# A change to a kernel

A Trainium2 kernel in raw Bass. Each change is traced through the code before it is run; then its result is given, and at the end why.

## The inputs

From the reference program:

~~~python
D_MODEL = 1024
BATCH = 1
SEQ = 256
DEPTH = 1
CTX_LEN = 256
GRID_W = 64
EPS = 1e-6
N_MOD = 9
D_FF = 2816
M_HEADS = 4
M_HD = 128
M_W = M_HEADS * M_HD
CONV_W = 3
CHUNK = 128
POOL_WINDOWS = (2, 4, 8, 16)
POOL_GROUPS = len(POOL_WINDOWS)
POOL_W = 512
POOL_GW = POOL_W // POOL_GROUPS
MIX_W = M_W + POOL_W
M_COLS = 3 * M_W + 4 * M_HEADS
IN_COLS = M_COLS + POOL_W
DEPTH_2 = 2
CHUNK_2 = 64
Q_BLOCK = 128
N_BRANCHES = 3
BRANCH_WIDTH = 512
SB_HEADS = 8
SB_HEAD_DIM = BRANCH_WIDTH // SB_HEADS
CONV_CHANNELS = BRANCH_WIDTH
CONV_WIDTH = 31
GLA_HEADS = 4
GLA_KEY_DIM = BRANCH_WIDTH // 2
GLA_VALUE_DIM = BRANCH_WIDTH
GLA_HEAD_K = GLA_KEY_DIM // GLA_HEADS
GLA_HEAD_V = GLA_VALUE_DIM // GLA_HEADS
GLA_GATE_RANK = 16
GLA_GATE_TAU = 16.0
NORM_EPS = 1e-6
IN_WIDTHS = (
    BRANCH_WIDTH, BRANCH_WIDTH, BRANCH_WIDTH,
    2 * CONV_CHANNELS,
    GLA_KEY_DIM, GLA_KEY_DIM, GLA_VALUE_DIM,
    GLA_VALUE_DIM,
    GLA_GATE_RANK,
    N_BRANCHES * D_MODEL,
)
def setup_inputs(seed=0):
    out = dict(first_inputs(seed))
    for name, value in second_inputs(seed + 1).items():
        if name != "x":
            out[name + "_2"] = value
    return out
def setup_inputs(seed=0):
    import zlib
    import numpy as np
    out = dict(_drawn_inputs(seed))
    spreads = {}
    factors = {'conv_b': 3.141,
     'i_bias': 6.059,
     'head_norm': 2.898,
     'conv_ln_b_2': 5.466,
     'gla_b_alpha_2': 8.0}
    for name, (base, spread) in spreads.items():
        noise = np.random.default_rng([zlib.crc32(name.encode()), seed]).standard_normal(out[name].shape)
        drawn = base * np.exp(spread * noise) if base else spread * noise
        out[name] = __import__('jax').numpy.asarray(drawn.astype(out[name].dtype))
    for name, factor in factors.items():
        out[name] = (out[name] * factor).astype(out[name].dtype)
    return out
~~~

## The kernel

This version passes the check below. Parts that the changes do not touch are left out, as marked.

~~~python
from contextlib import ExitStack
import numpy as np
import concourse.bass as bass
from concourse import mybir
F32 = mybir.dt.float32
F32R = mybir.dt.float32r
U16 = mybir.dt.uint16
ALU = mybir.AluOpType
ACT = mybir.ActivationFunctionType
AX = mybir.AxisListType.X
D, T, FF = 1024, 256, 2816
EPS = 1e-6
# ... lines 13 to 26 left out
NCOL = _at
# ... lines 28 to 66 left out
MODS = (0, 2, 1, 3, 6, 7, 8, 9, 4, 5, 12, 13, 10, 11, 14, 15, 16, 17)
# ... lines 68 to 80 left out
class Tables:
    def __init__(self, I):
        self.I = I
        self.units, self.subs, self.spent = [], [], []
        self.bank, self.uses, self.turn = {}, [0] * 8, 0
# ... lines 86 to 89 left out
        self.slot, self.due, self.before, self.holder = [], [], [], [None] * NSPL
# ... lines 91 to 105 left out
    def place(self):
# ... lines 107 to 109 left out
        if s in self.guard:
            kind, key, due, _ = self.guard.pop(s)
# ... lines 112 to 137 left out
        bank = self.dealt.get(key, bank)
        b = self.turn % 8 if bank is None else bank
        self.bank[key] = (b, self.uses[b])
# ... lines 141 to 164 left out
    def rows(self, src, n, chunk=None):
        w = src.shape[1]
        self.unit([(slice(0, n * w), n, src.rearrange("(k p) n -> p k n", p=128))], min(1024, n * w), max(1, n * w // 1024), chunk)
    def cols(self, w, c, width):
# ... lines 169 to 175 left out
    def mod(self, nb, bank=None):
# ... lines 177 to 193 left out
    def settle(self, bank=None):
# ... lines 195 to 241 left out
    def walk(self):
        I = self.I
# ... lines 244 to 340 left out
    def beside(self, g):
# ... lines 342 to 345 left out
        if g == 3:
            self.product(("v", "c"), 2, lambda: self.cols(w, 512, 512))
            self.product(("gin", "c"), 1, lambda: self.cols(w, 1536, 128))
        if g == 4:
            self.product(("u", "c"), 2, lambda: self.cols(w, 0, 512))
# ... lines 351 to 360 left out
    def latent(self):
        w = self.I["w_in"]
        self.product(("v", "x"), 2, lambda: self.cols(w, 512, 512))
        self.product(("og",), 2, lambda: self.cols(w, 1024, 512))
# ... lines 365 to 367 left out
        self.product(("gin", "x"), 1, lambda: self.cols(w, 1536, 128))
        self.product(("u", "x"), 2, lambda: self.cols(w, 0, 512))
        self.take("gi", "x")
        self.take("gf", "x")
        self.product(("pu",), 2, lambda: self.cols(w, 1552, 512))
# ... lines 373 to 395 left out
    def mixer(self, l):
        w = self.I["w_in_2"][l]
        put = lambda name, banks, c, width: self.product((name, l), banks, lambda: self.cols(w, c, width))
# ... lines 399 to 433 left out
        self.take("var", l, bank=turn(5))
# ... lines 435 to 449 left out
class Memory:
    def __init__(self, nc, stack, I, out):
        self.nc, self.I, self.out = nc, I, out
# ... lines 453 to 457 left out
        self.free = [sem(f"bank_free{i}") for i in range(8)]
        self.dve, self.act = sem("dve_step"), sem("act_step")
        self.pair_hi, self.xt_done = sem("pair_hi_done"), sem("xt_half_done")
        self.sil_done, self.sumsq, self.rstd, self.normed, self.x_new = (sem(n) for n in (
            "silu_done", "sumsq_done", "rstd_done", "normed_done", "x_half_new"))
        self.ld_cols, self.ld_ident, self.ld_x, self.ld_ctx, self.ld_sel = (sem(f"ld_{n}") for n in ("cols", "ident", "x", "ctx", "sel"))
# ... lines 464 to 485 left out
        self.eps_set, self.head_sum, self.head_root, self.conv_root = (sem(n) for n in ("eps_set", "head_sum", "head_root", "conv_root"))
# ... lines 487 to 496 left out
    def place(self):
# ... lines 498 to 508 left out
        self.cols, o = self.at(o, "cols", [128, NCOL + 3])
# ... lines 510 to 597 left out
        self.S, o = self.at(o, "S", [128, 8, 2, 129])
# ... lines 599 to 643 left out
    def place_mixer(self, o):
# ... lines 645 to 651 left out
        self.hst2, o = self.at(o, "hst2", [128, 4, 8])
        self.gv, o = self.at(o, "gv", [128, 2, 512])
        self.uC, o = self.at(o, "uC", [128, 4, 286])
# ... lines 655 to 668 left out
class Sync:
    def __init__(self, m, e):
        for u, sources in enumerate(m.t.units):
# ... lines 672 to 690 left out
            for part, n, src in sources:
# ... lines 692 to 695 left out
                e.dma_start(dst, src).then_inc(m.raw_in[u % NRAW], 16)
# ... lines 697 to 705 left out
class Pool:
    def __init__(self, m, e):
        self.m, self.e, self.t = m, e, m.t
        self.nstat, self.nsum, self.nfloor, self.nmean, self.nconv = 8, 16, 0, 0, 0
        I, t = m.I, m.t
        bias = lambda k: I["b_mod"][0:1, MODS[k] * 512:MODS[k] * 512 + 512]
        e.wait_ge(m.dve, 1)
        for k in range(2):
            e.dma_start(m.brow[0:2, k, :], bias(k).partition_broadcast(2)).then_inc(m.ld_bmod[k], 16)
        for k in range(2, 18):
# ... lines 716 to 719 left out
            if k == 12:
                e.dma_start(m.gb[:, :], I["gate_b"]).then_inc(m.ld_gate, 16)
                e.dma_start(m.wk[:, :, :], I["w_k"].rearrange("h d e -> d h e")).then_inc(m.ld_gate, 16)
                e.wait_ge(m.normed, 12)
# ... lines 724 to 743 left out
            if k < EARLY:
                e.dma_start(m.brow[0:2, k % 2, :], bias(k).partition_broadcast(2)).then_inc(m.ld_bmod[k % 2], 16)
            else:
# ... lines 747 to 749 left out
                e.dma_start(m.brow[0:1, k % 2, :], bias(k)).then_inc(m.ld_bmod[k % 2], 16)
# ... lines 751 to 764 left out
        for l in range(2):
            for j in range(3):
# ... lines 767 to 769 left out
                if j != 1:
                    floor = self.spread()
# ... lines 772 to 815 left out
    def rooted(self, o, mean, done):
# ... lines 817 to 819 left out
        e.tensor_tensor(o, mean, m.cols[:, NCOL:NCOL + mean.shape[-1]], ALU.pow).then_inc(done, 1)
# ... lines 821 to 824 left out
    def spread(self):
        m, e = self.m, self.e
        st, fl = self.stat(), self.stat()
        self.squared()
        self.squared()
        e.tensor_scalar(st[:, 2:4], st[:, 0:2], EPS, None, ALU.add).then_inc(m.mean_done, 1)
        self.rooted(st[:, 4:6], st[:, 2:4], m.pool_rstd)
        e.tensor_scalar(fl[:, 0:2], st[:, 0:2], 4 * EPS, 4 * EPS * EPS, ALU.mult, ALU.add).then_inc(m.floor_done, 1)
        self.nfloor += 1
        return fl
    def last(self, keys, res, renorm, late=False, floor=None):
        m, e = self.m, self.e
        st = [self.stat() for _ in range(2)]
# ... lines 838 to 841 left out
        for i in range(2):
# ... lines 843 to 846 left out
            e.tensor_scalar(st[i][:, 4:5], st[i][:, 1:2], st[i][:, 0:1], EPS / res ** 2 if floor is None else floor[:, i:i + 1],
# ... lines 848 to 851 left out
    def both(self, st, res, renorm):
        m = self.m
        for i in range(2):
            self.added(st[i], EPS / res ** 2)
# ... lines 856 to 858 left out
    def normalize(self):
        s = self.stat()
        self.added(s, EPS)
        self.rooted(s[:, 3:4], s[:, 4:5], self.m.pool_rstd)
class Tensor:
# ... lines 864 to 879 left out
    def evacuated(self, *key):
        b, n = self.t.bank[key]
        self.e.wait_ge(self.m.free[b], n + 1)
# ... lines 883 to 955 left out
    def turned(self, key, half, src):
        bank, full = self.bank(*key, half)
        for c in range(4):
            k = 4 * half + c
            ins = self.e.transpose(bank[:, c * 128:c * 128 + 128], src[:, k * 128:k * 128 + 128], self.m.ident[:, :])
        ins.then_inc(full, 1)
    def shape_z(self, key, i):
        m = self.m
        for half in range(2):
            self.nn += 1
            self.e.wait_ge(m.normed, self.nn)
# ... lines 967 to 982 left out
    def own(self, s, i):
        if s in (0, 2) and self.source[i]:
            self.evacuated(*self.source[i], s // 2)
        elif s in (0, 2):
            self.e.wait_ge(self.m.xt_done, self.ready[i] - (s == 0))
# ... lines 988 to 993 left out
        bank, full = self.bank("mod", nb)
# ... lines 995 to 1028 left out
        bank, full = self.bank("mod2", nb, 0)
# ... lines 1030 to 1035 left out
    def ffn(self, f, xT, shape, ahead, lead, tail, spots):
        m, e = self.m, self.e
        hTh, hTl = m.ffn[min(f, 2)][:2]
        self.product([("up", f, 0), ("up", f, 1)], xT, 2, 4, 2, 512, self.own, lead=lead, hooks={(0, spots[0]): lambda: shape(1)})
# ... lines 1040 to 1071 left out
    def first_block(self):
# ... lines 1073 to 1077 left out
        for half in range(2):
            for i in range(2):
                e.wait_ge(m.normed, 2 * i + half + 1)
# ... lines 1081 to 1098 left out
        self.own(2, 0)
        self.own(2, 1)
# ... lines 1101 to 1121 left out
        bank, full = self.bank("kt", i)
# ... lines 1123 to 1134 left out
    def beside(self, g):
# ... lines 1136 to 1140 left out
        if g == 3:
            self.product([("v", "c")], cT, 2, 4, 2, 512, lambda s, i: self.own(s, 2 + i))
# ... lines 1143 to 1161 left out
    def latent(self):
        m, e = self.m, self.e
        xT = (m.xTh, m.xTl)
        self.product([("v", "x"), ("og",)], xT, 2, 4, 2, 512, self.own, lead=6, hooks={(0, 5): lambda: self.shape_z(("sh1", 1), 1)})
# ... lines 1166 to 1189 left out
        bank, full = self.bank("TO", "x")
# ... lines 1191 to 1201 left out
        bank, full = self.bank("AO")
# ... lines 1203 to 1229 left out
        bank, full = self.bank("AV", k)
# ... lines 1231 to 1249 left out
    def mixer(self, l):
        m, e = self.m, self.e
        xT = (m.xTh, m.xTl)
        self.product([("gate0", l), ("gate5", l)], xT, 2, 4, 2, 512, self.own, lead=8,
# ... lines 1254 to 1265 left out
        bank, full = self.bank("la", l)
# ... lines 1267 to 1271 left out
        def values(p):
            b, _ = self.t.bank["bo", l, p // 2]
# ... lines 1274 to 1293 left out
        def scores(p):
# ... lines 1295 to 1298 left out
            for i, n in ((0, 256), (1, 128)):
                for x, (bank, _) in enumerate(pair):
# ... lines 1301 to 1366 left out
        self.product([("gate4", l)], xT, 2, 4, 2, 512, self.idle, between={0: lambda: averaged(1, "var")})
# ... lines 1368 to 1401 left out
class Scalar:
    def __init__(self, m, e):
# ... lines 1404 to 1407 left out
        e.dma_start(m.cols[:, 0:NCOL], m.I["cols"]).then_inc(m.ld_cols, 16)
# ... lines 1409 to 1416 left out
    def own(self):
        self.na += 1
        self.e.wait_ge(self.m.act, self.na)
    def fill(self):
# ... lines 1421 to 1441 left out
        elif q in t.paired:
            for k in range(8):
                a = t.gains[q][0] + k
                ins = e.activation(wh[:, k, :], raw[:, k, :], ACT.Copy, scale=m.cols[:, a:a + 1])
            ins.then_inc(m.whi_done, 1)
        else:
            a, n = t.gains[q]
            for k in range(n):
                c = slice(k * width // n, (k + 1) * width // n)
                ins = e.activation(wh[:, c], raw[:, c], ACT.Copy, scale=m.cols[:, a + k:a + k + 1])
# ... lines 1452 to 1460 left out
    def stream(self, nsub, lead=0, spot=1, before=None, then=None, between={}, each=None):
        if lead:
            ahead = self.used + self.pending
            self.force(ahead + min(lead, spot + 2))
            before()
            self.force(ahead + lead)
            if then:
                then()
            for _ in range(self.pending + lead):
                self.use()
            self.pending = 0
        for u in range(lead, nsub):
            self.force(self.used + 1)
            self.use()
            if u in between:
                between[u]()
            if each:
                each()
    def filled(self, *key):
        b, n = self.t.bank[key]
        self.e.wait_ge(self.m.full[b], n + 1)
        return self.m.psum[b], self.m.free[b]
    def evacuated(self, *key):
        b, n = self.t.bank[key]
        self.e.wait_ge(self.m.free[b], n + 1)
# ... lines 1486 to 1488 left out
    def hi(self, dst, src):
        self.n.pair += 1
        self.e.activation(dst, src, ACT.Copy).then_inc(self.m.pair_hi, 1)
    def square(self, ss, src, scale=1.0):
# ... lines 1493 to 1495 left out
        self.e.activation(self.m.junk[:, 0:src.shape[-1]], src, ACT.Square, scale=scale, accum_out=ss).then_inc(self.m.sumsq, 1)
    def shift(self, key, half, j, s, xTh, i):
        m, e = self.m, self.e
        sc, sh, k = m.gcol[:, j, s, :], m.modc[:, j, 0, s, :], 4 * half
        bank, free = self.filled(*key, half)
# ... lines 1501 to 1503 left out
        for c in range(4):
            ins = e.activation(full[:, c, :], bank[:, c * 128:c * 128 + 128], ACT.Identity,
                               scale=sc[:, k + c:k + c + 1], bias=sh[:, k + c:k + c + 1])
# ... lines 1507 to 1519 left out
    def gained(self, key, i):
        for half in range(2):
            bank, _ = self.filled(*key, half)
            self.hi(self.m.xTh[:, 4 * half:4 * half + 4, i * 128:i * 128 + 128], bank[:, :].rearrange("p (c n) -> p c n", c=4))
    def normalize(self, x, z, ready=None, loaded=None):
# ... lines 1525 to 1534 left out
        for half in range(2):
            c = slice(half * 512, half * 512 + 512)
            e.activation(z[:, c], x[:, c], ACT.Copy, scale=st[:, 3:4]).then_inc(m.normed, 1)
    def renormalize(self, x, z, ready, between):
# ... lines 1539 to 1546 left out
        for half in range(2):
            c = slice(half * 512, half * 512 + 512)
            e.activation(z[:, c], x[:, c], ACT.Copy, scale=st[:, 3:4]).then_inc(m.normed, 1)
# ... lines 1550 to 1563 left out
    def words(self, f, g):
        m, e = self.m, self.e
        hTh, _, words, _, _, turned = m.hidden(f)[:6]
# ... lines 1567 to 1573 left out
    def gate(self, f, g, sil, rs=None):
        m, e = self.m, self.e
        for i in range(2):
            bank, _ = self.filled("up", f, g, i)
            if g >= 2:
                self.evacuated("up", f, g - 2, i)
            e.activation(sil[:, 2 * (g % 2) + i, :], bank[:, 0:256], ACT.Silu, scale=1.0 if rs is None else rs[:, i:i + 1]).then_inc(m.sil_done, 1)
    def ffn(self, f, scaled, renorm, ahead, lead, tail, spot, fills):
# ... lines 1582 to 1589 left out
        def scales():
            nonlocal rs
            st, _ = self.stat(), self.stat()
# ... lines 1593 to 1597 left out
        self.stream(8, lead=lead, spot=spot, before=before, then=scales if scaled else None)
# ... lines 1599 to 1611 left out
    def last(self, nsub, keys, res, renorm, ahead, tail, fills, late=False, between={}):
        m, e = self.m, self.e
        pre, weighed, new, norm, shaped, new1, norm1 = FILLS[fills]
        st = [self.stat() for _ in range(2)]
        def weigh(half, i):
            bank, _ = self.filled(*keys[half][i])
# ... lines 1618 to 1652 left out
        bank, free = self.filled("up", f, g, 0)
# ... lines 1654 to 1658 left out
    def hide_rows(self, f, g):
        m, e = self.m, self.e
        hg = m.first[3]
        for i in range(2):
            bank, _ = self.filled("up", f, g, i)
# ... lines 1664 to 1676 left out
    def first_block(self):
# ... lines 1678 to 1680 left out
        e.activation(m.sct[:, :, 0:2], m.cols[:, CV["c"]:CV["c"] + 16].rearrange("p (k s) -> p k s", s=2), ACT.Silu).then_inc(m.c_silu, 1)
        e.wait_ge(m.ld_ctx, 16)
        st = [self.stat() for _ in range(2)]
# ... lines 1684 to 1686 left out
        for i in range(2):
            self.n.rstd += 1
            e.wait_ge(m.rstd, self.n.rstd)
            for half in range(2):
                c = slice(half * 512, half * 512 + 512)
                e.activation(m.zc[:, i, c], m.xc[:, i, c], ACT.Copy, scale=st[i][:, 3:4]).then_inc(m.normed, 1)
# ... lines 1693 to 1698 left out
        self.stream(8, between={5: lambda: self.hide("c", 0)})
# ... lines 1700 to 1708 left out
        st = [self.stat() for _ in range(2)]
        for u in range(2 * NG):
            self.force(self.used + 1)
            if u == NG - 1:
                for i in range(2):
                    bank, _ = self.filled("dn", "c", 0, 0, i)
# ... lines 1715 to 1718 left out
        def post(i):
            bank, _ = self.filled("dn", "c", 0, 1, i)
# ... lines 1721 to 1736 left out
    def log_gates(self, part, R):
# ... lines 1738 to 1742 left out
        self.own()
        e.activation(t1, t1, ACT.Exp, scale=-1.0).then_inc(m.act, 1)
        self.own()
        e.activation(t1, t1, ACT.Ln, bias=1.0).then_inc(m.lf_log, 1)
    def context_gates(self):
        m, e = self.m, self.e
        e.wait_ge(m.po_dve, 1)
        for c in range(2):
            cs = slice(c * 128, c * 128 + 128)
            ins = e.activation(m.Rc[:, 1, cs], m.Rc[:, 5, cs], ACT.Exp, bias=m.mst[:, 5 + c:6 + c])
# ... lines 1753 to 1758 left out
    def keys(self, tiles, kt):
        for n, i in enumerate(tiles):
            bank, free = self.filled("kt", i)
            self.e.activation(kt[:, n, :], bank[:, :], ACT.Copy, scale=float(128) ** -0.5).then_inc(free, 1)
# ... lines 1763 to 1778 left out
    def latent(self):
        m, e = self.m, self.e
        self.stream(8, lead=6, spot=5, before=lambda: self.shape(("sh1", 1), 1, 0, m.xTh))
# ... lines 1782 to 1788 left out
        self.stream(4, between={0: lambda: self.log_gates("x", m.Rx), 1: self.latent_conv, 3: self.decays})
# ... lines 1790 to 1793 left out
        for h in range(4):
            bank, _ = self.filled("qk", h)
# ... lines 1796 to 1807 left out
        for k in range(8):
            row = k // 4 * 32 + k % 4
            bank, _ = self.filled("E", k)
            if k >= 4:
                self.filled("AV", k - 4)
            for i in range(2):
                ins = e.activation(m.E[:, k % 4, i * 128:i * 128 + 128], bank[:, i * 128:i * 128 + 128], ACT.Exp, bias=m.Cx[:, i, row:row + 1])
# ... lines 1815 to 1827 left out
        for h in range(2):
            bank, _ = self.filled("ho", "ml", h)
            self.hi(m.xTh[:, 2 * h:2 * h + 2, :].rearrange("p c n -> p (c n)"), bank[:, :])
        self.force(self.used + 6)
    def attended(self, k):
        m, e = self.m, self.e
        bank, free = self.filled("AV", k)
        e.wait_ge(m.den_done, k + 1)
        for i in range(2):
            ins = e.activation(m.fullb[:, i, k * 128:k * 128 + 128], bank[:, i * 256:i * 256 + 128], ACT.Copy, scale=m.den[:, k, 2 + i:3 + i])
        ins.then_inc(free, 1)
    def decays(self):
# ... lines 1840 to 1844 left out
        e.activation(m.PO[:, 3, :], m.PO[:, 3, :], ACT.Exp, scale=-1.0)
        for c in range(2):
            cs = slice(c * 128, c * 128 + 128)
            e.activation(m.PO[:, 1, cs], cm[:, cs], ACT.Exp, scale=-1.0, bias=m.mst[:, 2 + c:3 + c])
            ins = e.activation(m.PO[:, 5, cs], w[:, cs], ACT.Exp, bias=m.mst[:, 7 + c:8 + c])
# ... lines 1850 to 1855 left out
    def mixer(self, l):
# ... lines 1857 to 1859 left out
        def evac(o, func, *key, scale=1.0, cols=slice(0, 512)):
            bank, free = self.filled(*key)
            e.activation(o, bank[:, cols], func, scale=scale).then_inc(free, 1)
        self.stream(8, lead=8, spot=7, before=before)
# ... lines 1864 to 1869 left out
            evac(m.sg[:, 2 * i:2 * i + 2, :].rearrange("p c n -> p (c n)"), ACT.Sigmoid, "cg", l, i)
        self.stream(4)
        for name, o, scale in (("sq", m.qT, 64.0 ** -0.5), ("sk", m.kT, 1.0)):
            self.stream(4)
            for i in range(2):
                evac(o[:, 2 * i:2 * i + 2, :].rearrange("p c n -> p (c n)"), ACT.Copy, name, l, i, scale=scale)
        self.stream(4)
        for i in range(2):
            evac(m.sv[:, i, :], ACT.Copy, "sv", l, i)
        self.stream(1)
        self.stream(2)
        evac(m.gq[:, :, :].rearrange("p c n -> p (c n)"), ACT.Copy, "gq", l, 0, scale=64.0 ** -0.5)
        self.stream(4)
        for i in range(2):
            e.wait_ge(m.gv_done, 2 * l + i + 1)
            evac(m.gr[:, i, 0:256], ACT.Silu, "gvr", l, i, cols=slice(256, 512))
        self.stream(2)
        for i in range(2):
            evac(m.gr[:, i, 256:512], ACT.Silu, "gr", l, i, cols=slice(0, 256))
        e.preload_act_table_set("natural_log_exp_and_others")
        l1 = m.l1[:, :, :].rearrange("p t n -> p (t n)")
        bank, _ = self.filled("la", l)
        e.activation(l1, bank[:, :], ACT.Abs).then_inc(m.act, 1)
        self.own()
        e.activation(l1, l1, ACT.Exp, scale=-1.0).then_inc(m.act, 1)
        self.own()
        e.activation(l1, l1, ACT.Ln, bias=1.0).then_inc(m.la_ln, 1)
        step = [0]
        def values(h):
            if h % 4 == 3:
                bank, _ = self.filled("bo", l, h // 4)
                hp = h // 2
                self.hi(m.bT[0][0][:, hp - 1:hp + 1, :].rearrange("p c n -> p (c n)"), bank[:, :])
        def sticks(h):
            e.wait_ge(m.stick_mm, 8 * l + h + 1)
            b, n = self.t.bank["sc", l, h]
            e.activation(m.ex[:, h % 3, :], m.psum[b][:, 0:384], ACT.Exp).then_inc(m.free[b], 1)
        def scores(h):
            bank, _ = self.filled("sc", l, h)
            x = m.ex[:, h % 3, :]
            if h in (5, 6):
                self.filled("bo", l, 0)
            elif h >= 3:
                e.wait_ge(m.value_mm, 2 * l + 1 + (h == 7))
            e.activation(x, bank[:, 0:384], ACT.Abs).then_inc(m.act, 1)
            self.own()
            e.activation(x, x, ACT.Exp, scale=-1.0).then_inc(m.act, 1)
            self.own()
            e.activation(x, x, ACT.Ln, bias=1.0).then_inc(m.ln_done, 1)
        def each():
            n = step[0]
            step[0] += 1
            if 2 <= n < 10:
                values(n - 2)
            if 1 <= n < 9:
                sticks(n - 1)
            if n < 8:
                scores(n)
        def keys():
            for i in range(2):
                bank, _ = self.filled("gk", l, i)
                e.activation(m.gk[:, i, :], bank[:, 0:256], ACT.Copy).then_inc(m.gk_done, 1)
        def opens(c):
            for i in range(2):
                evac(m.gate[:, c, i, :], ACT.Copy, f"gate{c}", l, i)
        self.stream(4, between={3: keys}, each=each)
        bank, free = self.filled("ch", l)
        e.activation(m.lam[:, :], bank[:, 0:8], ACT.Exp).then_inc(free, 1)
        e.wait_ge(m.la_done, l + 1)
        evac(l1, ACT.Exp, "gt", l)
        self.stream(4, between={3: lambda: opens(1)}, each=each)
        H, M = (m.z[:, i, :].rearrange("p (t n) -> p t n", t=2) for i in range(2))
        def reads():
            for i in range(2):
                for x in range(2):
                    bank, free = self.filled("go", l, i, x)
                    o = H[:, i, :].rearrange("p (a b n) -> p a b n", a=2, b=2)[:, :, x, :]
                    e.activation(o, bank[:, 0:256].rearrange("p (a n) -> p a n", a=2), ACT.Copy).then_inc(free, 1)
            self.evacuated("go", l, 1, 1)
            e.activation(M, H, ACT.Square).then_inc(m.hsq_done, 1)
# ... lines 1950 to 1962 stand in the diff
        root(m.hst2[:, 2, :], m.hst2[:, 1, :], m.hst2[:, 0, :], 1.0 / 128, m.head_root)
        def squares():
            self.evacuated("mu", l)
            e.activation(m.sg[:, :, :], y, ACT.Square).then_inc(m.cvs_done, 1)
        def heads():
            for h in range(2):
                bank, _ = self.filled("ho", l, h)
                self.hi(m.bT[2][0][:, 2 * h:2 * h + 2, :].rearrange("p c n -> p (c n)"), bank[:, :])
        self.stream(4, between={1: squares, 2: heads})
        opens(3)
        def opened(c):
            if c in (3, 4):
                self.evacuated(f"gate{c}", l, 1)
# ... lines 1976 to 1983 stand in the diff
        for c in OPENED[4:]:
            opened(c)
        self.force(self.used + 4)
        for c in range(4):
            a = CV["lng"] + 4 * l + c
            b = CV["lnb"] + 4 * l + c
            e.wait_ge(m.cvn_done, 4 * l + c + 1)
            e.activation(y[:, c, :], y[:, c, :], ACT.Silu, scale=m.cols[:, a:a + 1], bias=m.cols[:, b:b + 1]).then_inc(m.act, 1)
            self.own()
            self.hi(m.bT[1][0][:, c, :], y[:, c, :])
            if c == 1:
                self.force(self.used + 5)
        def merge(half):
            if half:
                self.force(self.used + 4)
            for i in range(2):
                bank, _ = self.filled("mg", l, i, half)
                self.hi(m.xTh[:, 4 * half:4 * half + 4, i * 128:i * 128 + 128], bank[:, :].rearrange("p (c n) -> p c n", c=4))
            self.limit = len(self.t.subs)
        for g in (0, 2, 1):
            for half in range(2):
                self.stream(2, between={1: lambda: merge(0)} if g == 1 and half else {})
        self.limit = self.t.first["wo2", l, 0] + 5
        self.last(4, [[("wo2", l, half, i) for i in range(2)] for half in range(2)], 1.0, False, lambda: self.gained(("sh", 3 + 2 * l, 0), 0), TAIL, "wo2", late=True,
                  between={0: lambda: merge(1)})
class Vector:
    def __init__(self, m, e):
        self.m, self.e, self.t, self.n = m, e, m.t, Halves()
        self.limit = len(m.t.subs)
        self.lq = self.used = self.nv = self.nmod = self.nopen = self.pending = self.nscale = self.npool = 0
        self.first_block()
        for l in range(2):
            gp = [m.gp[:, 0, :]] * 2
            self.ffn(2 + 2 * l, True, gp, True, lambda: self.gained(("shm", l, 0), 0), LEAD, TAIL, 5, "mixer", loaded=16 * (3 * l + 1))
            self.mixer(l, gp)
            self.ffn(3 + 2 * l, True, gp, False, (lambda: self.gained(("sh", 4, 0), 0)) if l == 0 else None, LEAD, TAIL, 5, "ffn",
                     loaded=16 * (3 * l + 3))
    def step(self):
        self.nv += 1
        return self.nv
    def own(self):
        self.e.wait_ge(self.m.dve, self.step())
    def fill(self):
        m, e, t = self.m, self.e, self.t
        q = self.lq
        u, j, width = t.subs[q]
        e.wait_ge(m.whi_done, q + 1)
        wh, wl, raw = m.wh[t.slot[q]][:, 0:width], m.wl[t.slot[q]][:, 0:width], m.raw[:, u % NRAW, j * width:(j + 1) * width]
        if q in t.paired:
            wh, raw = (v.rearrange("p (k n) -> p k n", k=8) for v in (wh, raw))
            wh, wl, raw = wh[:, :, 0:64], wh[:, :, 64:128], raw[:, :, 0:64]
        if t.gains[q] is None:
            e.tensor_tensor(wl, raw, wh.bitcast(F32), ALU.subtract).then_inc(m.wlo_done, 1)
        elif q in t.paired:
            for k in range(8):
                a = t.gains[q][0] + k
                ins = e.scalar_tensor_tensor(out=wl[:, k, :], in0=raw[:, k, :], scalar=m.cols[:, a:a + 1], in1=wh[:, k, :].bitcast(F32),
                                             op0=ALU.mult, op1=ALU.subtract)
            ins.then_inc(m.wlo_done, 1)
        else:
            a, n = t.gains[q]
            for k in range(n):
                c = slice(k * width // n, (k + 1) * width // n)
                ins = e.scalar_tensor_tensor(out=wl[:, c], in0=raw[:, c], scalar=m.cols[:, a + k:a + k + 1], in1=wh[:, c].bitcast(F32),
                                             op0=ALU.mult, op1=ALU.subtract)
            ins.then_inc(m.wlo_done, 1)
        if q in t.part:
            n, kh, k = t.part[q]
            self.mod_part(n, kh, k)
            self.mod_part(n, kh, k + 1)
        self.lq += 1
    def force(self, n):
        while self.lq < n:
            self.fill()
    def use(self):
        self.used += 1
        while self.lq < self.limit and self.t.due[self.lq] <= self.used:
            self.fill()
    def stream(self, nsub, lead=0, spot=1, before=None, then=None, between={}, each=None):
        if lead:
            ahead = self.used + self.pending
            self.force(ahead + min(lead, spot + 2))
            before()
            self.force(ahead + lead)
            if then:
                then()
            for _ in range(self.pending + lead):
                self.use()
            self.pending = 0
        for u in range(lead, nsub):
            self.force(self.used + 1)
            self.use()
            if u in between:
                between[u]()
            if each:
                each()
    def filled(self, *key):
        b, n = self.t.bank[key]
        self.e.wait_ge(self.m.full[b], n + 1)
        return self.m.psum[b], self.m.free[b]
    def evacuated(self, *key):
        b, n = self.t.bank[key]
        self.e.wait_ge(self.m.free[b], n + 1)
    def held(self, *key):
        b, _ = self.t.bank[key]
# ... lines 2089 to 2095 left out
    def lo(self, dst, src, hi):
        self.n.pair += 1
        self.e.wait_ge(self.m.pair_hi, self.n.pair)
        return self.e.tensor_tensor(dst, src, hi.bitcast(F32), ALU.subtract)
    def rsqrt(self, y, h, u, done, pause=None):
# ... lines 2101 to 2103 left out
        self.own()
        e.tensor_scalar(y.bitcast(I32), y.bitcast(I32), -1.0, float(0x5f3759df - 2 ** 22 - 2 ** 31), ALU.mult, ALU.add).then_inc(m.dve, 1)
        for n in range(3):
            self.own()
            if y.shape[-1] == 1:
                e.scalar_tensor_tensor(out=u, in0=y, scalar=h, in1=y, op0=ALU.mult, op1=ALU.mult).then_inc(m.dve, 1)
            else:
                e.tensor_tensor(u, y, y, ALU.mult).then_inc(m.dve, 1)
                self.own()
                e.tensor_tensor(u, u, h, ALU.mult).then_inc(m.dve, 1)
            self.own()
            ins = e.scalar_tensor_tensor(out=y, in0=u, scalar=-1.5, in1=y, op0=ALU.add, op1=ALU.mult)
            ins.then_inc(m.dve if n < 2 or done is None else done, 1)
            if n == 0 and pause:
                pause()
        if done is None:
            self.own()
    def normalize(self):
# ... lines 2122 to 2124 left out
        e.tensor_scalar(st[:, 0:1], st[:, 0:1], D * EPS, None, ALU.add).then_inc(m.dve, 1)
# ... lines 2126 to 2129 left out
        self.own()
# ... lines 2131 to 2134 left out
        bank, free = self.filled(*key, half)
# ... lines 2136 to 2166 left out
        bank, free = self.filled("mod", nb)
# ... lines 2168 to 2170 left out
    def mod_part(self, n, kh, k):
# ... lines 2172 to 2182 left out
        src = m.brow[:, n % 2, :] if kh == k == 0 else row
        ins = e.scalar_tensor_tensor(out=row, in0=m.raw[:, u % NRAW, k * 512:k * 512 + 512], scalar=m.sct[:, 4 * kh + k, 0:1], in1=src,
# ... lines 2185 to 2190 left out
    def summed(self, n):
# ... lines 2192 to 2199 left out
        bank, free = self.filled("mod2", nb, 0)
        if kind == 0:
            ins = e.tensor_copy(m.modc[:, j, 0, 0, cs], bank[:, 0:4])
        elif kind == 1:
            a = CV["np1"] + 8 * j + half * 4
            ins = e.scalar_tensor_tensor(out=m.gcol[:, j, 0, cs], in0=bank[:, 0:4], scalar=1.0, in1=m.cols[:, a:a + 4], op0=ALU.add, op1=ALU.mult)
# ... lines 2206 to 2209 left out
    def settle(self):
# ... lines 2211 to 2216 left out
        if kind < 2:
            bank, free = self.filled("mod2", nb, 0)
            cs = slice(half * 4, half * 4 + 4)
            for s in range(2):
                src = bank[:, s:8:2]
                if kind == 0:
                    ins = e.tensor_copy(m.modc[:, j, 0, s, cs], src)
                else:
                    a = CV["np1"] + 8 * j + half * 4
                    ins = e.scalar_tensor_tensor(out=m.gcol[:, j, s, cs], in0=src, scalar=1.0, in1=m.cols[:, a:a + 4], op0=ALU.add, op1=ALU.mult)
# ... lines 2227 to 2234 left out
    def words(self, f, g):
        m, e = self.m, self.e
        hTh, hTl, words, _, _, turned = m.hidden(f)[:6]
# ... lines 2238 to 2254 left out
    def ffn(self, f, scaled, gp, renorm, ahead, lead, tail, spot, fills, loaded=None):
        m, e = self.m, self.e
        _, _, _, htok, _, _, sil = m.ffn[min(f, 2)]
# ... lines 2258 to 2262 left out
        self.stream(8, lead=lead, spot=spot, before=before)
# ... lines 2264 to 2278 left out
    def post(self, x, z, st, res, floor):
# ... lines 2280 to 2282 left out
        self.own()
# ... lines 2284 to 2287 left out
    def last(self, nsub, keys, gp, renorm, ahead, tail, fills, late=False, loaded=None, between={}):
        m, e = self.m, self.e
        pre, weighed, new, norm, shaped, new1, norm1 = FILLS[fills]
        st = [self.stat() for _ in range(2)]
# ... lines 2292 to 2344 left out
        bank, free = self.filled("up", f, g, 1)
# ... lines 2346 to 2361 left out
    def first_block(self):
# ... lines 2363 to 2365 left out
        e.memset(m.cols[:, NCOL:NCOL + 2], -0.5).then_inc(m.dve, 1)
        e.memset(m.cols[:, NCOL + 2:NCOL + 3], EPS).then_inc(m.eps_set, 1)
        for _ in range(3):
# ... lines 2369 to 2384 left out
        self.stream(8, between={5: lambda: self.hide("c", 0)})
# ... lines 2386 to 2397 left out
        st, floor = [self.stat() for _ in range(2)], [0, 0]
        def weigh(half, i):
# ... lines 2400 to 2403 left out
            if half == 0:
                e.tensor_scalar(st[i][:, 0:1], st[i][:, 0:1], D * EPS, None, ALU.add).then_inc(m.dve, 1)
# ... lines 2406 to 2439 left out
    def biased(self, part, R):
# ... lines 2441 to 2444 left out
        for n, name, col in ((0, "gf", 1), (3, "gi", 0)):
            src, free = self.filled(name, part)
            e.tensor_scalar(R[fw, n, :], src[fw, 0:256], m.gb[fw, col:col + 1], None, ALU.add)
            e.tensor_scalar(R[bw, n, :], src[bw, 0:256][:, ::-1], m.gb[bw, col:col + 1], None, ALU.add).then_inc(free, 1)
    def logged(self, part, R, count):
# ... lines 2450 to 2452 left out
        self.own()
    def run(self, part, R, c0, done=None):
# ... lines 2455 to 2463 left out
        self.own()
        for c in range(2):
# ... lines 2466 to 2468 left out
            self.own()
            e.tensor_scalar(m.mst[:, 5 + k:6 + k], cm[:, e0:e1], -1.0, None, ALU.mult).then_inc(m.dve, 1)
            self.step()
            e.tensor_tensor(m.mst[:, k + 1:k + 2], b[:, e0:e1], cm[:, e0:e1], ALU.add).then_inc(done if done and c else m.dve, 1)
            if not (done and c):
                self.own()
    def conv1(self, uP, u):
# ... lines 2476 to 2478 left out
        for h in range(4):
            uh = u[:, h, :]
            c0, c1, c2 = (m.cols[:, CV["cw1"] + 4 * j + h:CV["cw1"] + 4 * j + h + 1] for j in range(3))
            cb = m.cols[:, CV["cb1"] + h:CV["cb1"] + h + 1]
            e.tensor_scalar(uh, uP[:, h, 1:257], c1, cb, ALU.mult, ALU.add).then_inc(m.dve, 1)
            self.own()
            e.scalar_tensor_tensor(out=uh, in0=uP[:, h, 0:256], scalar=c0, in1=uh, op0=ALU.mult, op1=ALU.add).then_inc(m.dve, 1)
            self.own()
# ... lines 2487 to 2495 left out
        bank, free = self.filled("gin", name, 0)
        self.e.tensor_copy(g16[:, :], bank[:, 0:256]).then_inc(free, 1)
    def beside(self, g):
# ... lines 2499 to 2503 left out
        if g == 3:
# ... lines 2505 to 2511 left out
            for _ in range(3):
# ... lines 2513 to 2541 left out
    def latent(self):
        m, e = self.m, self.e
        self.stream(8, lead=6, spot=5, before=lambda: self.shape(("sh1", 1), 1, 0, (m.xTh, m.xTl)))
# ... lines 2545 to 2551 left out
        self.stream(4, between={2: lambda: self.biased("x", m.Rx)})
        self.stream(4, between={0: lambda: self.conv1(m.uPx, m.u), 1: self.latent_gates, 3: self.latent_out})
# ... lines 2554 to 2567 left out
        bank, free = self.filled("TO", "x")
# ... lines 2569 to 2585 left out
        bank, free = self.filled("AO")
# ... lines 2587 to 2603 left out
        def pooled(n):
            bank, free = self.filled("pool", n)
            for g in range(2):
                s = CV["ps"] + 2 * n + g
                ins = e.tensor_scalar(m.yT[:, n, g * 256:g * 256 + 256], bank[:, g * 256:g * 256 + 256], m.cols[:, s:s + 1], None, ALU.mult)
# ... lines 2609 to 2648 left out
    def attended(self, k):
        m, e = self.m, self.e
        d, h, dn = k // 4, k % 4, m.den[:, k, :]
        bank, free = self.filled("AV", k)
        sums = bank[:, 128:512:256]
        e.scalar_tensor_tensor(out=dn[:, 0:2], in0=sums, scalar=-1.0, in1=m.Cx[:, 2:4, d * 32 + h], op0=ALU.mult, op1=ALU.max).then_inc(m.dve, 1)
        self.own()
        e.tensor_tensor(dn[:, 0:2], sums, dn[:, 0:2], ALU.max).then_inc(m.dve, 1)
        self.own()
# ... lines 2658 to 2661 left out
        self.own()
        self.evacuated("AV", k - 4)
        for i in range(2):
            hh, src = m.fullb[:, i, h * 128:h * 128 + 128], bank[:, i * 256:i * 256 + 128]
            ins = e.scalar_tensor_tensor(out=hh, in0=src, scalar=dn[:, 2 + i:3 + i], in1=hh, op0=ALU.mult, op1=ALU.add)
        ins.then_inc(free, 1)
    def head_rms(self, M, st, count):
        m, e = self.m, self.e
        e.wait_ge(m.hsq_done, count)
        if M is not None:
            e.tensor_reduce(st[:, 0, :].rearrange("p (t h) -> p t h", h=4), M.rearrange("p t (h n) -> p t h n", h=4), AX, ALU.add).then_inc(m.dve, 1)
            self.own()
        e.tensor_scalar(st[:, 1, :], st[:, 0, :], 0.5 / 128, 0.5 * EPS, ALU.mult, ALU.add).then_inc(m.dve, 1)
        self.own()
# ... lines 2676 to 2689 left out
    def mixer(self, l, gp):
# ... lines 2691 to 2694 left out
        def tap():
# ... lines 2696 to 2698 left out
            for c in range(4):
                a = CV["cw2"] + 124 * l + 4 * j + c
                b = CV["cb2"] + 4 * l + c
                w_ = m.cols[:, a:a + 1]
                if j == 0:
                    e.tensor_scalar(y[:, c, :], m.uC[:, c, 0:256], w_, m.cols[:, b:b + 1], ALU.mult, ALU.add).then_inc(m.dve, 1)
                    prior[c] = self.step()
                else:
                    e.wait_ge(m.dve, prior[c])
                    ins = e.scalar_tensor_tensor(out=y[:, c, :], in0=m.uC[:, c, j:j + 256], scalar=w_, in1=y[:, c, :], op0=ALU.mult, op1=ALU.add)
# ... lines 2709 to 2713 left out
        self.stream(8, lead=8, spot=7, before=lambda: self.gained(("shm", l, 1), 1))
        self.filled("gate5", l, 1)
        e.memset(m.uC[:, :, 0:30], 0.0)
        self.stream(4)
        self.stream(4)
        for i in range(2):
            self.evacuated("cg", l, i)
            bank, free = self.filled("ca", l, i)
            e.tensor_tensor(m.uC[:, 2 * i:2 * i + 2, 30:286], m.sg[:, 2 * i:2 * i + 2, :],
                            bank[:, :].rearrange("p (c n) -> p c n", c=2), ALU.mult).then_inc(free, 1)
        self.evacuated("ca", l, 1)
        def several(n):
            for _ in range(n):
                tap()
        self.stream(4, each=tap)
        self.stream(4, each=lambda: several(2))
        several(1)
        self.stream(4, each=tap)
        self.stream(1)
        bank, free = self.filled("lr", l, 0)
        e.tensor_copy(m.lr[0:96, :], bank[0:96, 0:256]).then_inc(free, 1)
        self.stream(2)
        self.stream(4)
        for i in range(2):
            bank, _ = self.filled("gvr", l, i)
            e.tensor_copy(m.gv[:, i, 256:512], bank[:, 0:256]).then_inc(m.gv_done, 1)
        tap()
        self.stream(2)
        several(2)
        step = [0]
        def values(h):
            if h % 4 == 3:
                bank, free = self.held("bo", l, h // 4)
                hp = h // 2
                o = [t[:, hp - 1:hp + 1, :].rearrange("p c n -> p (c n)") for t in m.bT[0]]
                self.lo(o[1], bank[:, :], o[0]).then_inc(free, 1)
        def scores(h):
            bank, free = self.held("sc", l, h)
            e.wait_ge(m.ln_done, 8 * l + h + 1)
            if h >= 2:
                e.wait_ge(m.stick_mm, 8 * l + h - 1)
            e.scalar_tensor_tensor(out=m.spl[:, h % 2, :], in0=bank[:, 0:384], scalar=0.0, in1=m.ex[:, h % 3, :],
                                   op0=ALU.max, op1=ALU.add).then_inc(m.spl_done, 1)
        def each():
            n = step[0]
            step[0] += 1
            several((0, 1, 1, 2, 2, 1, 0, 0, 2, 2, 0, 0)[n])
            if 2 <= n < 10:
                values(n - 2)
            if n < 8:
                scores(n)
            if n in (6, 7):
                chunks(2 * n - 12, 2 * n - 11)
        bank, free = self.held("la", l)
        lav = m.la[:, :, :].rearrange("p t n -> p (t n)")
        e.wait_ge(m.la_ln, l + 1)
        e.scalar_tensor_tensor(out=lav, in0=bank[:, :], scalar=0.0, in1=m.l1[:, :, :].rearrange("p t n -> p (t n)"),
                               op0=ALU.min, op1=ALU.subtract).then_inc(free, 1)
        self.evacuated("la", l)
        e.tensor_scalar(lav, lav, 1.0 / 16, None, ALU.mult).then_inc(m.la_done, 1)
        def keys():
            for i in range(2):
                bank, free = self.held("gk", l, i)
                e.wait_ge(m.gk_done, 2 * l + i + 1)
                e.tensor_copy(m.gv[:, i, 0:256], bank[:, 256:512]).then_inc(free, 1)
        self.stream(4, between={3: keys}, each=each)
        self.evacuated("gt", l)
        e.tensor_tensor(m.gk[:, :, :], m.gk[:, :, :], m.l1[:, :, :], ALU.mult).then_inc(m.kd_done, 1)
        self.evacuated("gr", l, 1)
        for i in range(2):
            e.tensor_tensor(m.gr[:, i, :], m.gr[:, i, :], m.gn[:, :], ALU.mult).then_inc(m.dve, 1)
            self.step()
        def chunk(c):
            if c == 0:
                self.evacuated("ch", l)
            bank, free = self.filled("gs", l, c % 2)
            if c == 3:
                self.evacuated("gs", l, 0)
            elif c:
                e.wait_ge(m.state_done, 2 * l + c)
            for p in range(2):
                for x in range(2):
                    r = slice(64 * x, 64 * x + 64)
                    o, src = m.Sg[r, p, c, :], bank[r, c // 2 * 256 + p * 128:c // 2 * 256 + p * 128 + 128]
                    if c == 0:
                        ins = e.tensor_copy(o, src)
                    else:
                        ins = e.scalar_tensor_tensor(out=o, in0=m.Sg[r, p, c - 1, :], scalar=m.lam[r, p * 4 + c:p * 4 + c + 1], in1=src,
                                                     op0=ALU.mult, op1=ALU.add)
            ins.then_inc(free if c >= 2 else m.state_done, 1)
        def chunks(*cs):
            for c in cs:
                chunk(c)
        H, M = (m.z[:, i, :].rearrange("p (t n) -> p t n", t=2) for i in range(2))
        self.stream(4, each=each)
# ... lines 2809 to 2818 stand in the diff
            for c in range(4):
                ins = e.tensor_tensor(y[:, c, :], y[:, c, :], bank[:, 0:256], ALU.subtract)
            ins.then_inc(free, 1)
# ... lines 2822 to 2832 stand in the diff
            for i in range(2):
                bank, free = self.held("mg", l, i, half)
                d = slice(4 * half, 4 * half + 4), slice(i * 128, i * 128 + 128)
                self.lo(m.xTl[:, d[0], d[1]], bank[:, :].rearrange("p (c n) -> p c n", c=4), m.xTh[:, d[0], d[1]]).then_inc(free, 1)
            self.limit = len(self.t.subs)
        for g in (0, 2, 1):
            if g == 2:
                for c in range(4):
                    self.lo(m.bT[1][1][:, c, :], y[:, c, :], m.bT[1][0][:, c, :]).then_inc(m.bt_done, 1)
            for half in range(2):
                self.stream(2, between={1: lambda: merge(0)} if g == 1 and half else {})
                for i in range(2):
                    c = 2 * g + half
                    o, gg = m.mg[:, i, half * 512:half * 512 + 512], m.gate[:, c, i, :]
                    bank, free = self.filled("br", l, g, half, i)
                    e.wait_ge(m.open_done, 12 * l + 2 * OPENED.index(c) + i + 1)
                    if g == 0:
                        e.tensor_tensor(o, gg, bank[:, :], ALU.mult).then_inc(free, 1)
                    else:
                        e.tensor_tensor(m.tm[:, i, :], gg, bank[:, :], ALU.mult).then_inc(m.dve, 1)
                        self.own()
                        e.tensor_tensor(o, o, m.tm[:, i, :], ALU.add).then_inc(free, 1)
        self.limit = self.t.first["wo2", l, 0] + 5
        self.last(4, [[("wo2", l, half, i) for i in range(2)] for half in range(2)], gp, False,
                  lambda: self.gained(("sh", 3 + 2 * l, 0), 0), TAIL, "wo2", late=True, loaded=16 * (3 * l + 2),
                  between={0: lambda: merge(1)})
def build(nc, ins, out):
    with ExitStack() as stack:
        m = Memory(nc, stack, ins, out)
        block = stack.enter_context(nc.Block())
        @block.sync
        def _(e):
            Sync(m, e)
        @block.gpsimd
        def _(e):
            Pool(m, e)
        @block.scalar
        def _(e):
            Scalar(m, e)
        @block.vector
        def _(e):
            Vector(m, e)
        @block.tensor
        def _(e):
            Tensor(m, e)
def layout(inputs):
    g = {k: np.ascontiguousarray(v) for k, v in inputs.items()}
    a = {"x": g["x"][0], "ctx": g["ctx"][0], "w_mod": g["w_mod"][0], "b_mod": g["b_mod"], "ffn_w_in": g["ffn_w_in"][0],
         "ffn_w_out": g["ffn_w_out"][0], "w_in": g["w_in"][0], "w_out": g["w_out"][0], "w_q": g["w_q"][0], "w_k": g["w_k"][0],
         "pool_w": g["pool_w"][0], "norm_post": g["norm_post"][0], "norm_post_2": g["norm_post_2"], "head_norm": g["head_norm"],
         "gla_norm_g_2": g["gla_norm_g_2"], "gla_w_alpha_2": g["gla_w_alpha_2"], "gla_b_alpha_2": g["gla_b_alpha_2"]}
    for k in ("ffn1_w_gate_2", "ffn1_w_up_2", "ffn1_w_down_2", "ffn2_w_gate_2", "ffn2_w_up_2", "ffn2_w_down_2", "w_in_2", "w_branch_2", "w_out_2"):
        a[k] = g[k]
    col = lambda v: v.reshape(-1, 128).T
    cc = np.stack([g["c"].reshape(8, 128), g["c_ctx"].reshape(8, 128)], 1).reshape(16, 128).T
    a["cols"] = np.concatenate([cc, col(g["norm_pre"]), col(g["norm_pre_2"]), col(g["conv_w"]), col(g["conv_b"]), col(g["pool_scale"]),
                                col(g["conv_w_2"]), col(g["conv_b_2"]), col(g["conv_ln_g_2"]), col(g["conv_ln_b_2"])], 1)
    gb = np.zeros((64, 2), g["i_bias"].dtype)
    for n, k in enumerate(("i_bias", "f_bias")):
        for d in range(2):
            gb[32 * d:32 * d + 4, n] = g[k][0, d]
    a["gate_b"] = gb
    a.update(constants())
    return {k: np.ascontiguousarray(v) for k, v in a.items()}
def kernel(**inputs):
    import concourse.bacc as _bacc
    from concourse.bass_utils import run_bass_kernel_spmd as _run
    nc = _bacc.Bacc("TRN2", target_bir_lowering=False, num_devices=1)
    arrays, ins = {}, {}
    for name, a in layout(inputs).items():
        arrays[f"in_{name}"] = a
        ins[name] = nc.dram_tensor(f"in_{name}", a.shape, mybir.dt.from_np(a.dtype), kind="ExternalInput").ap()
    out = nc.dram_tensor("out_0", (T, D), F32, kind="ExternalOutput").ap()
    build(nc, ins, out)
    r = _run(nc, [arrays], core_ids=[0])
    return r.results[0]["out_0"].reshape(1, T, D)
~~~

## The check

Each version is built for the chip and then run in the instruction-level simulator with its race detector on. The run must end, and the outputs must be finite and agree with the reference within bounds. A version can fail by a data race, a semaphore race, a deadlock, NaN or inf, wrong values, a read of memory that it has not written, or a refusal by the build. The simulator fills memory that was never written with NaN and refuses most reads of bytes that still belong to an earlier tile.

## Change 1, to the kernel above

~~~diff
--- before.py
+++ after.py
@@ -1950,13 +1950,9 @@
         self.stream(4, between={1: reads}, each=each)
         opens(2)
         y = m.junk[:, :].rearrange("p (c n) -> p c n", c=4)
-        def root(o, log, src, scale, done, free=None):
-            ins = e.activation(log, src, ACT.Ln, scale=scale, bias=m.cols[:, NCOL + 2:NCOL + 3])
-            ins.then_inc(*((free, 1) if free else (m.act, 1)))
-            if free:
-                self.evacuated("var", l)
-            else:
-                self.own()
+        def root(o, log, src, scale, done):
+            e.activation(log, src, ACT.Ln, scale=scale, bias=m.cols[:, NCOL + 2:NCOL + 3]).then_inc(m.act, 1)
+            self.own()
             e.activation(o, log, ACT.Exp, scale=-0.5).then_inc(done, 1)
         e.wait_ge(m.eps_set, 1)
         e.wait_ge(m.head_sum, l + 1)
@@ -1976,8 +1972,8 @@
             for i in range(2):
                 e.activation(m.gate[:, c, i, :], m.gate[:, c, i, :], ACT.Sigmoid).then_inc(m.open_done, 1)
         def first():
-            bank, free = self.filled("var", l)
-            root(m.uC[:, 1, 0:256], m.uC[:, 0, 0:256], bank[:, 0:256], 1.0, m.conv_root, free)
+            bank, _ = self.filled("var", l)
+            root(m.uC[:, 1, 0:256], m.uC[:, 0, 0:256], bank[:, 0:256], 1.0, m.conv_root)
             opened(OPENED[0])
         self.stream(4, between={0: first, **{n: lambda n=n: opened(OPENED[n]) for n in range(1, 4)}})
         opens(4)
@@ -2809,10 +2805,23 @@
         def head_sums():
             e.wait_ge(m.hsq_done, 2 + l)
             e.tensor_reduce(m.hst2[:, 0, :].rearrange("p (t h) -> p t h", h=4), M.rearrange("p t (h n) -> p t h n", h=4), AX, ALU.add).then_inc(m.head_sum, 1)
+            e.wait_ge(m.head_sum, l + 1)
         self.stream(4, between={3: head_sums}, each=each)
         while taps:
             tap()
+        def refine(y, u, h, done=None):
+            e.tensor_tensor(u, y, y, ALU.mult).then_inc(m.dve, 1)
+            self.own()
+            e.tensor_tensor(u, u, h, ALU.mult).then_inc(m.dve, 1)
+            self.own()
+            e.scalar_tensor_tensor(out=y, in0=u, scalar=1.5, in1=y, op0=ALU.add, op1=ALU.mult).then_inc(done or m.dve, 1)
+            if not done:
+                self.own()
+        h = m.hst2[:, 3, :]
+        e.tensor_scalar(h, m.hst2[:, 0, :], -0.5 / 128, -0.5 * EPS, ALU.mult, ALU.add).then_inc(m.dve, 1)
+        self.own()
         e.wait_ge(m.head_root, l + 1)
+        refine(m.hst2[:, 2, :], m.hst2[:, 1, :], h)
         self.head_gate(M, H, m.gr, m.hst2)
         def centred():
             bank, free = self.filled("mu", l)
@@ -2822,11 +2831,16 @@
         self.stream(4, between={0: centred})
         self.head_split(l, m.bT[2])
         n4 = m.uC[:, :, 0:256]
+        def spread():
+            bank, free = self.filled("var", l)
+            e.tensor_scalar(n4[:, 2, :], bank[:, 0:256], -0.5, -0.5 * EPS, ALU.mult, ALU.add).then_inc(m.dve, 1)
+            self.own()
+            e.wait_ge(m.conv_root, l + 1)
+            refine(n4[:, 1, :], n4[:, 3, :], n4[:, 2, :], free)
         def normed():
-            e.wait_ge(m.conv_root, l + 1)
             for c in range(4):
                 e.tensor_tensor(y[:, c, :], y[:, c, :], n4[:, 1, :], ALU.mult).then_inc(m.cvn_done, 1)
-        self.stream(4, between={1: normed})
+        self.stream(4, between={0: spread, 1: normed})
         def merge(half):
             if half:
                 self.force(self.used + 4)
~~~

### Trace

1. Hunks, in order.
 - Scalar `root`: loses its `free` argument. The Ln always increments `m.act`, followed by `self.own()`.
 - Scalar `first`: still waits for and reads PSUM bank "var"; no longer frees it. Writes `m.uC[:, 0, 0:256]` and `m.uC[:, 1, 0:256]`, increments `m.conv_root`.
 - Vector `head_sums`: adds a wait on `m.head_sum`.
 - Vector `refine`: new, with a use on `m.hst2` rows 1 to 3 and semaphore `m.dve`.
 - Vector `spread`: new, reads bank "var", writes `n4` rows 2, 3 and 1 (`m.uC`), increments `m.dve` and `free` of "var".
 - Vector `normed`: loses its wait on `m.conv_root`; the stream runs `{0: spread, 1: normed}`.

2. Scalar semaphore counts. `own` does `self.na += 1` and waits `m.act` at that value. The old "var" path incremented `free` and waited `evacuated`; the new one makes one `m.act` increment and one `own`. For l = 0 and l = 1 the head and the "var" call each add one to both sides. The Exp reads `log` after that wait. Balanced; this closes.

3. Head branch: does `h` read the sum before it lands? `head_sums` increments `m.head_sum` at the reduce and then `e.wait_ge(m.head_sum, l + 1)`: 1 for l = 0, 2 for l = 1. After it, `e.tensor_scalar(h, m.hst2[:, 0, :], ...)` reads finished bytes. Scalar also reads row 0 for its Ln, and these two reads of SBUF need no order. `hst2` is `[128, 4, 8]`, so row 3 exists.

4. Head refinement against Scalar. `refine` overwrites row 1, which is Scalar's log, and row 2, which is Scalar's root. Vector first waits `e.wait_ge(m.head_root, l + 1)`, which Scalar's Exp raises, and that Exp is the last reader of row 1 and the writer of row 2. Row 0 was read by the Ln, which finished before the Exp through `own`. No conflict there.

5. Head arithmetic and counts. With v the mean plus EPS, h = -0.5·v (scale -0.5/128, addend -0.5·EPS). u = y·y·h, and y becomes (u + 1.5)·y, which is the Newton step for v to the power -0.5. `m.dve` gets one increment from `h` and three from `refine`, against four `own` calls. The last `own` precedes `head_gate`, so its reads of row 2 are ordered. Correct.

6. The conv arithmetic. `n4[:, 2, :]` = -0.5·bank - 0.5·EPS is again -0.5·v with scale 1.0, and the Scalar seed uses Ln of v with scale 1.0. Values agree. Two `m.dve` increments inside `refine` meet two `own` calls, and the one before it has its own; the third instruction signals `free`. The counts hold.

7. Is the "var" bank freed too early or twice? Only `refine(..., free)` now increments it. Vector's own bank read finished at the `own` after the `tensor_scalar`. Scalar's Ln finished before Exp, and Exp raises `conv_root`, which Vector waits for before `refine`. So one increment comes after both reads. That closes, and the count per use stays one.

8. Who orders the two reads of bank "var"? Scalar: `bank, _ = self.filled("var", l)` and then the Ln on `bank[:, 0:256]`. Vector: `bank, free = self.filled("var", l)` and then `e.tensor_scalar(n4[:, 2, :], bank[:, 0:256], ...)`. Both wait on the same `m.full[b]` at the same n + 1, and `m.conv_root` is waited on by Vector only after its read. Preceding fills do not help: Vector's fill waits `m.whi_done`, which Scalar raised before entering `first`, not after its Ln.
 The two engines may thus read the same bank and the same 128 partitions at once. The Trainium skill's page on PSUM states that ScalarE read against VectorE read on one bank and quadrant raises `PSUM_COLLISION` and returns wrong data. Other shared banks in this code are ordered: "la" by `e.wait_ge(m.la_ln, l + 1)`, "gk" by `m.gk_done`, "gvr" by `m.gv_done`. Here no such wait stands. This is a bank conflict.

9. `uC` rows 2 and 3: does anything else still use them? Taps read `m.uC[:, c, j:j + 256]` on Vector, and `while taps: tap()` drains them before this stream. Scalar's `first` touches rows 0 and 1 only. `n4[:, 3, :]` is written as u before it is read, with an `own` between. Row 1 is Scalar's until `conv_root`. Nothing further fails here.

10. `normed` after `spread`: who makes `n4[:, 1, :]` finished? The last instruction of `refine` writes it with `.then_inc(done or m.dve, 1)`, done being `free`, and `if not done: self.own()` is skipped. `normed` then opens straight with `e.tensor_tensor(y[:, c, :], y[:, c, :], n4[:, 1, :], ALU.mult)`; its only wait was deleted, and there is no `evacuated("var", l)`.
 Between them lie `self.force(self.used + 1)` and `self.use()` at u = 1. These may issue fills, which wait on `m.whi_done` and signal `m.wlo_done`. An ordinary fill never waits on the `free` of "var". A fill that runs `mod_part` has left-out lines.
 The Trainium skill's page on VectorE says the drain does not make a same-engine read-after-write safe without a semaphore; one intervening op was measured to remove staleness, but that gives no recorded order. With fills already ahead, the read may even follow directly. For c = 0 the read of row 1 is unordered with its writer, in both layers.

11. Other consequences. `cvn_done` still receives four increments per layer, and Scalar waits `4 * l + c + 1`: 1 to 4, then 5 to 8. No wait lacks an increment, since Scalar's `first` never waits on Vector's `spread`, and Vector waits only on `conv_root`. A deadlock has no support. Operands are legal: fp32, one PSUM input, 128 partitions from 0.

12. Ranking. The simultaneous reads of "var" in step 8 come first in time and have no order on either side. The unguarded read of `n4[:, 1, :]` in step 10 follows a few instructions later and holds on every schedule as far as the printed waits show. Both are unordered accesses to the same memory, so the expected failure is a data race, with values a lesser possibility.

Verdict before the run: it fails with a data race (chance of passing: 4 in 100).

### Result

The version failed with a data race.

~~~text
PsumBankConflict: PSUM bank conflict (core 0): DVE READ(bank2) and the earlier Activation READ(bank2) both use PSUM bank 2, partitions 0-31, and nothing orders them: the earlier instruction is Activation instruction #933 and engine DVE is only synchronized with Activation instructions through #932.
Prior Instruction I-3657 : ACT Activation wait:S[bank_full2]>=35 out=[dt.float32@uC_204_set:[[1144, 128], [1, 256]]] in=[dt.float32@bank2_set:[[512, 128], [1, 256]], dt.float32@cols_62_set+382:[[383, 128], [1, 1]], 1, 0] func=ActivationFunctionType.Ln  update:S[act_step]++1
Current Instruction I-7817 : DVE TensorScalarPtr wait:S[bank_full2]>=35 out=[dt.float32@uC_204_set+572:[[1144, 128], [1, 256]]] in=[dt.float32@bank2_set:[[512, 128], [1, 256]], -0.5, -0.0000005] op0=AluOpType.mult reverse0=False op1=AluOpType.add reverse1=False apply_transpose=False is_tensor_scalar_addr=False is_scalar_tensor_tensor=False is_tensor_tensor_scan=False negate_second_output=False  update:S[dve_step]++1
  Fi
~~~

## Trying a fix

Step 8 found it: DVE I-7817 is `spread`'s `tensor_scalar`, and Activation I-3657 (#933) is `root`'s Ln; both read bank2, while DVE is synchronized only through #932. Step 10's unordered read of `n4[:, 1, :]` also needs a wait. The message is cut after `Fi`.

~~~diff
--- before.py
+++ after.py
@@ -2834,9 +2834,10 @@
         def spread():
             bank, free = self.filled("var", l)
+            e.wait_ge(m.conv_root, l + 1)
             e.tensor_scalar(n4[:, 2, :], bank[:, 0:256], -0.5, -0.5 * EPS, ALU.mult, ALU.add).then_inc(m.dve, 1)
             self.own()
-            e.wait_ge(m.conv_root, l + 1)
             refine(n4[:, 1, :], n4[:, 3, :], n4[:, 2, :], free)
         def normed():
+            self.evacuated("var", l)
             for c in range(4):
                 e.tensor_tensor(y[:, c, :], y[:, c, :], n4[:, 1, :], ALU.mult).then_inc(m.cvn_done, 1)
~~~

`conv_root` comes from the Exp, which waits for the Ln, so Vector's bank read now follows Scalar's. `evacuated("var", l)` puts `normed` after the last write of `n4[:, 1, :]`. No increment changes, and Scalar's `first` waits for nothing in `spread`, so a deadlock is unlikely. The remaining risk lies in left-out uses of `hst2` rows 1 and 3 and in later users of the bank's semaphore. Chance of passing: 90 in 100.

The patched version passed the check.

The run confirms that the patched version passes, though it was not run on a chip; it does not prove that the `evacuated("var", l)` line was needed, since no run tested it alone. The patch cures the conflict and keeps both refinements. It gives up the overlap of `spread`'s `tensor_scalar` with Scalar's Ln and Exp. The bank also stays held until the last instruction of `refine`, although its last reader is the `tensor_scalar`.

## Why change 1 failed

The rule comes from the Trainium skill's page on PSUM, and the message agrees: two engines must not access one bank and quadrant at once, reads against reads included. Before the change Vector did not read "var"; Scalar alone read and freed it.

On a chip the kernel's results would be harmed when the reads overlap: the page measured `PSUM_COLLISION` and mostly wrong data for ScalarE-read against VectorE-read. That overlap was not run for this kernel.

The trace in hindsight. Step 8 decided it, and it holds. The message settles one thing that the trace had to leave to reasoning: no earlier fill ordered the pair, although part of the fill code was left out.

Step 10 named a second fault, which the printed code supports. The first run stopped before it, and the patched version closes it together with the first, so no run showed it. Step 10 hedged about left-out lines of `mod_part`; the conflict of step 8 does not rest on them.

To carry over. When a change gives a second engine an access to a bank and quadrant of PSUM that another engine already reads or writes, check that a wait orders the two accesses, two reads included, since a shared wait on the bank being full does not order two readers; check too that the increment freeing the bank follows every reader.
